# A change to a kernel

A Trainium2 kernel in Tile for eight cores. Each change is traced through the code before it is run; then its result is given, and at the end why.

## The inputs

From the reference program:

~~~python
D_MODEL = 1024
BATCH = 1
SEQ = 1024
DEPTH = 2
N_A = DEPTH // 2
N_B = DEPTH - N_A
N_HEADS = 16
HEAD_DIM = D_MODEL // N_HEADS
CONV_W = 31
FFN_DIM = 2816
FFN_CONV_W = 3
PLE_DIM = 256
Q_BLOCK = 128
LN_EPS = 1e-5
DN_ALPHA = (2.0 * DEPTH) ** 0.25
DN_BETA = (8.0 * DEPTH) ** -0.25
kernel_name = "yoco_conformer_stickbreaking_hybrid"
_drawn_inputs = setup_float32
def setup_float32(seed: int = 0) -> dict:
    key = jax.random.key(0)
    ks = jax.random.split(key, 32)
    D, F = D_MODEL, FFN_DIM
    def nrm(k, shape, scale):
        return jax.random.normal(k, shape, jnp.float32) * scale
    return {
        "x": nrm(ks[0], (BATCH, SEQ, D), 1.0),
        "p": nrm(ks[1], (DEPTH, BATCH, SEQ, PLE_DIM), 1.0),
        "a_pw1_w": nrm(ks[2], (N_A, D, 2 * D), D ** -0.5),
        "a_pw1_b": nrm(ks[3], (N_A, 2 * D), 0.02),
        "a_dw_w": nrm(ks[4], (N_A, CONV_W, D), CONV_W ** -0.5),
        "a_dw_b": nrm(ks[5], (N_A, D), 0.02),
        "a_ln_g": 1.0 + nrm(ks[6], (N_A, D), 0.02),
        "a_ln_b": nrm(ks[7], (N_A, D), 0.02),
        "a_pw2_w": nrm(ks[8], (N_A, D, D), D ** -0.5 * DN_BETA),
        "a_pw2_b": nrm(ks[9], (N_A, D), 0.02),
        "b_wq": nrm(ks[10], (N_B, D, D), D ** -0.5),
        "kv_wk": nrm(ks[11], (D, D), D ** -0.5),
        "kv_wv": nrm(ks[12], (D, D), D ** -0.5 * DN_BETA),
        "b_wo": nrm(ks[13], (N_B, D, D), D ** -0.5 * DN_BETA),
        "ln_mix_g": 1.0 + nrm(ks[14], (DEPTH, D), 0.02),
        "ln_mix_b": nrm(ks[15], (DEPTH, D), 0.02),
        "ffn_w_up": nrm(ks[16], (DEPTH, D, F), D ** -0.5),
        "ffn_w_gate": nrm(ks[17], (DEPTH, D, F), D ** -0.5),
        "ffn_conv_w": nrm(ks[18], (DEPTH, FFN_CONV_W, F), FFN_CONV_W ** -0.5),
        "ffn_conv_b": nrm(ks[19], (DEPTH, F), 0.02),
        "ffn_w_down": nrm(ks[20], (DEPTH, F, D), F ** -0.5 * DN_BETA),
        "ple_w_gate": nrm(ks[21], (DEPTH, D, D), D ** -0.5),
        "ple_w_proj": nrm(ks[22], (DEPTH, PLE_DIM, D), PLE_DIM ** -0.5 * DN_BETA),
        "ln_ffn_g": 1.0 + nrm(ks[23], (DEPTH, D), 0.02),
        "ln_ffn_b": nrm(ks[24], (DEPTH, D), 0.02),
    }
def setup_float32(seed=0):
    import zlib
    import numpy as np
    out = dict(_drawn_inputs(seed))
    spreads = {}
    factors = {'a_pw1_b': 8.0,
     'a_dw_b': 6.757,
     'a_ln_g': 62.629,
     'a_ln_b': 66.828,
     'a_pw2_b': 23.549,
     'ffn_conv_b': 8.0}
    for name, (base, spread) in spreads.items():
        noise = np.random.default_rng([zlib.crc32(name.encode()), seed]).standard_normal(out[name].shape)
        drawn = base * np.exp(spread * noise) if base else spread * noise
        out[name] = __import__('jax').numpy.asarray(drawn.astype(out[name].dtype))
    for name, factor in factors.items():
        out[name] = (out[name] * factor).astype(out[name].dtype)
    return out
def setup_inputs():
    return {k: jnp.asarray(v).astype(jnp.bfloat16) for k, v in setup_float32(0).items()}
~~~

## The kernel

This version passes the check below.

~~~python
import numpy as np
import ml_dtypes
import concourse.bass as bass
from concourse import mybir
BF = mybir.dt.bfloat16
F32 = mybir.dt.float32
F16 = mybir.dt.float16
ACTF = mybir.ActivationFunctionType
OP = mybir.AluOpType
ALPHA = float((2.0 * 2) ** 0.25)
EPS = 1e-5
MASKV = -60000.0
D = 1024
TAPS = 31
FS = 352
MW = (128, 128, 96)
def input_shard_spec():
    c8 = ("core_a", "core_b", "hbm")
    return {
        "a_dw_w": (None, None, c8),
        "a_dw_b": (None, c8),
        "b_wq": (None, None, c8),
        "kv_wk": (None, c8),
        "kv_wv": (None, c8),
        "ffn_w_up": (None, None, c8),
        "ffn_w_gate": (None, None, c8),
        "ffn_conv_w": (None, None, c8),
        "ffn_conv_b": (None, c8),
    }
def _constants():
    i = np.arange(128)
    ident = np.eye(128)
    negl = -(i[:, None] >= i[None, :]).astype(np.float64)
    negone = -np.ones((128, 128))
    mask = np.where(i[:, None] < i[None, :], 0.0, MASKV)
    mean = np.full((128, 128), 1.0 / D)
    ident2 = (i[:, None] % 64 == np.arange(64)[None, :]).astype(np.float64)
    cb = np.concatenate([ident, ident2, negl, negone, mask, mean], axis=1).astype(np.float32)
    pair = 0.5 * (i[:, None] % 64 == i[None, :] % 64)
    meanf = np.full((128, 128), 1.0 / D)
    neghalf = np.full((128, 64), -0.5)
    eps = np.concatenate([np.zeros((128, 1)), np.full((128, 1), EPS / 128)], axis=1)
    cf = np.concatenate([pair, meanf, neghalf, eps, np.ones((128, 128))], axis=1).astype(np.float32)
    return cb.astype(ml_dtypes.bfloat16), cf
def kernel(tc, ins, outs):
    nc = tc.nc
    G8 = [list(range(8))]
    out = outs[0]
    cb_np, cf_np = _constants()
    cb_d = nc.inline_tensor(cb_np, name="cst_b")
    cf_d = nc.inline_tensor(cf_np, name="cst_f")
    pid_sp = nc.sync.partition_id()
    pid_pl = nc.gpsimd.partition_id()
    with (
        tc.sbuf_pool(name="P", bufs=1) as P,
        tc.sbuf_pool(name="U", bufs=1) as U,
        tc.sbuf_pool(name="U2", bufs=1) as U2,
        tc.psum_pool(name="PS", bufs=1) as PS,
        tc.manual_schedule(),
    ):
        def big(name):
            return PS.tile([128, 2, 512], F32, name=name, tag="big", bufs=3, offset=0)
        def one(name):
            return PS.tile([128, 512], F32, name=name, tag="one", bufs=6, offset=0)
        def bank(name, i):
            return PS.tile([128, 512], F32, name=name, tag=f"b{i}", bufs=1, offset=i * 2048)
        def warm(n):
            ps = one(f"warm{len(warms)}")
            warms.append(ps)
            for k in range(n):
                nc.tensor.matmul(ps[:], pw1[:, 0, 0, :], x0T[0][:, 0, :], start=True, stop=True)
        warms = []
        def sm(name):
            return PS.tile([128, 512], F32, name=name, tag="sm", bufs=2, offset=12288)
        cb = P.tile([128, 704], BF, name="cb")
        cf = P.tile([128, 450], F32, name="cf")
        nc.sync.dma_start(out=cb[:, 0:192], in_=cb_d[:, 0:192])
        def sync_dep(ins, on):
            tc.add_manual_dep(
                ins.ins, on.ins.name, mybir.DependencyInfo(mybir.DependencyClass.Sync, mybir.DependencyReason.DATA)
            )
        bulk = []
        tick = P.tile([1, 8], F32, name="tick")
        def pace():
            return nc.gpsimd.memset(tick[:, 0:1], 0.0)
        def table(func):
            nc.scalar.activation(tick[:, 4:5], tick[:, 4:5], func)
        def load(out_ap, in_ap, after=None):
            d = nc.sync.dma_start(out=out_ap, in_=in_ap)
            if after is not None:
                sync_dep(d, after)
            if len(bulk) >= 3:
                sync_dep(d, bulk[-3])
            bulk.append(d)
        def load_xtok(h, q):
            if h == 0:
                t = U2.tile([128, 2, D], BF, name=f"xtok{h}{q}", offset=q * 4096)
            else:
                t = U.tile([128, 2, D], BF, name=f"xtok{h}{q}", offset=q * 4096)
            o = h * 512 + q * 256
            for a in range(2 if h + q == 0 else 1):
                n = 1 if h + q == 0 else 2
                nc.sync.dma_start(
                    out=t[:, a:a + n, :], in_=ins["x"][0, o + a * 128:o + (a + n) * 128, :].rearrange("(a p) d -> p a d", p=128)
                )
            return t
        x_tok = {}
        x_tok[0, 0] = load_xtok(0, 0)
        nc.vector.memset(tick[:], 0.0)
        vrow = P.tile([128, 128], BF, name="vrow")
        nc.vector.memset(vrow[:], 0.0)
        nc.scalar.dma_start(out=vrow[0:31, :], in_=ins["a_dw_w"][0])
        nc.scalar.dma_start(out=vrow[31:32, :], in_=ins["a_dw_b"][:, :])
        nc.gpsimd.dma_start(
            out=vrow[32:34, :], in_=ins["a_pw1_b"][0].rearrange("(s n) -> s n", s=2)[:, bass.ds(pid_pl * 128, 128)]
        )
        pw1 = U.tile([128, 8, 2, 128], BF, name="pw1", offset=36864)
        pw1src = ins["a_pw1_w"][0].rearrange("(k p) (s n) -> p k s n", p=128, s=2)
        x_tok[0, 1] = load_xtok(0, 1)
        for s in (1, 0):
            nc.sync.dma_start(out=pw1[:, :, s, :], in_=pw1src[:, :, s, bass.ds(pid_sp * 128, 128)])
        x_tok[1, 0] = load_xtok(1, 0)
        x_tok[1, 1] = load_xtok(1, 1)
        ident = cb[:, 0:128]
        ident2 = cb[:, 128:192]
        negl = cb[:, 192:320]
        negone = cb[:, 320:448]
        maskt = cb[:, 448:576]
        meanw = cb[:, 576:704]
        pairf = cf[:, 0:128]
        meanf = cf[:, 128:256]
        neghalf = cf[:, 256:320]
        epsf = cf[:, 320:322]
        onesf = cf[:, 322:450]
        x0T = []
        def load_xT(h):
            xT = P.tile([128, 8, 512], BF, name=f"x0T{h}", tag=f"XA{h}")
            for q in range(2):
                dst = xT[:, :, q * 256:(q + 1) * 256].rearrange("p (g k) (a t) -> p g k a t", g=2, a=2)
                pss = []
                for g in range(2):
                    ps = one(f"xtr{h}{q}{g}")
                    psb = ps[:].bitcast(BF).rearrange("p (k a t) -> p k a t", k=4, a=2)
                    pss.append(psb)
                for i in range(16):
                    g, k, a = (i // 4 % 2, i % 4, i // 8) if h + q == 0 else (i // 8, i % 4, i // 4 % 2)
                    kk = g * 4 + k
                    nc.tensor.transpose(pss[g][:, k, a, :], x_tok[h, q][:, a, kk * 128:(kk + 1) * 128], ident)
                for g in range(2):
                    psb = pss[g]
                    if g == 0:
                        last = nc.vector.tensor_copy(dst[:, g], psb)
                    else:
                        nc.scalar.copy(dst[:, g], psb)
            x0T.append(xT)
            return last
        load_xT(0)
        vT = P.tile([128, 80], F32, name="vT")
        def vtrans(rows, c0, n):
            ps = sm(f"vps{c0}")
            psb = ps[:].bitcast(BF)
            nc.tensor.transpose(psb[:, 0:128], rows[:], ident)
            nc.vector.tensor_copy(vT[:, c0:c0 + n], psb[:, 0:n])
        vtrans(vrow, 0, 34)
        dwb = vT[:, 31:32]
        ba = vT[:, 32:33]
        bg = vT[:, 33:34]
        lngT = vT[:, 58:66]
        lnbT = vT[:, 66:74]
        def cw(l, k, m):
            c = 34 + m * 6 + l * 3 + k
            return vT[0:MW[m], c:c + 1]
        def cbias(l, m):
            c = 52 + m * 2 + l
            return vT[0:MW[m], c:c + 1]
        diag = U2.tile([128, TAPS, 64], BF, name="diag", offset=8192)
        for a, b in ((0, 16), (16, TAPS)):
            nc.vector.tensor_tensor(
                diag[:, a:b, :], ident2.unsqueeze(1).to_broadcast([128, b - a, 64]),
                vT[:, a:b].unsqueeze(2).to_broadcast([128, b - a, 64]), OP.mult,
            )
        HGO = 8192 + 4096
        hg = U2.tile([128, 32 + 1024], BF, name="hg", offset=HGO)
        nc.vector.memset(hg[:, 0:32], 0.0)
        SGO = HGO + 2112
        def run(gen, n=None):
            while n is None or n > 0:
                if next(gen, done) is done:
                    return
                if n is not None:
                    n -= 1
        done = object()
        def glu(h):
            sg = U2.tile([128, 512], BF, name=f"sg{h}", tag="sg", offset=SGO)
            for s in (1, 0):
                ps = one(f"glu{h}{s}")
                for k in range(8):
                    nc.tensor.matmul(ps[:], pw1[:, k, s, :], x0T[h][:, k, :], start=(k == 0), stop=(k == 7))
                    if k == 3:
                        yield
                if s == 1:
                    nc.scalar.activation(sg[:], ps[:], ACTF.Sigmoid, bias=bg)
                yield
            nc.vector.scalar_tensor_tensor(
                hg[:, 32 + 512 * h:32 + 512 * h + 512], ps[:], ba, sg[:], op0=OP.add, op1=OP.mult
            )
        run(glu(0))
        load_xT(1)
        hsend = []
        for h in range(2):
            t = P.tile([128, 3, 512], BF, name=f"hsend{h}")
            nc.gpsimd.memset(t[96:128, 2, :], 0.0)
            hsend.append(t)
        vrow2 = P.tile([128, 128], BF, name="vrow2")
        nc.vector.memset(vrow2[:], 0.0)
        nc.gpsimd.dma_start(out=vrow2[24:32, :], in_=ins["a_ln_g"][0].rearrange("(k p) -> k p", p=128))
        nc.gpsimd.dma_start(out=vrow2[32:40, :], in_=ins["a_ln_b"][0].rearrange("(k p) -> k p", p=128))
        for m in range(3):
            r0 = m * 6
            nc.gpsimd.dma_start(
                out=vrow2[r0:r0 + 6, 0:MW[m]],
                in_=ins["ffn_conv_w"].rearrange("l k f -> (l k) f")[:, m * 128:m * 128 + MW[m]],
            )
            r1 = 18 + m * 2
            nc.gpsimd.dma_start(out=vrow2[r1:r1 + 2, 0:MW[m]], in_=ins["ffn_conv_b"][:, m * 128:m * 128 + MW[m]])
        def load_sq(name, src, tag, after=None):
            t = P.tile([128, 8, D], BF, name=name, tag=tag)
            v = src.rearrange("(k p) n -> p k n", p=128)
            for q in range(4):
                load(t[:, 2 * q:2 * q + 2, :], v[:, 2 * q:2 * q + 2, :], after if q == 0 else None)
            return t
        nc.sync.dma_start(out=cb[:, 192:704], in_=cb_d[:, 192:704])
        nc.sync.dma_start(out=cf[:], in_=cf_d[:, :])
        pw2b = U.tile([128, 512], BF, name="pw2b", offset=30720)
        for nh in range(2):
            nc.sync.dma_start(
                out=pw2b[nh * 64:nh * 64 + 64, :], in_=ins["a_pw2_b"][0, nh * 512:nh * 512 + 512].partition_broadcast(64)
            )
        xres = []
        for h in range(2):
            t = U.tile([128, 512], BF, name=f"xres{h}", offset=31744 + 1024 * h)
            for nh in range(2):
                nc.sync.dma_start(
                    out=t[nh * 64:nh * 64 + 64, :],
                    in_=ins["x"][0, bass.ds(pid_sp * 64 + h * 512, 64), nh * 512:nh * 512 + 512],
                )
            xres.append(t)
        pw2 = load_sq("pw2", ins["a_pw2_w"][0], "wsq")
        bc = {}
        def load_bc(nm):
            t = P.tile([128, 2, 512], BF, name=f"bc_{nm}")
            for nh in range(2):
                nc.sync.dma_start(
                    out=t[nh * 64:nh * 64 + 64], in_=ins[nm][:, nh * 512:nh * 512 + 512].partition_broadcast(64)
                )
            bc[nm] = t
        def load_ug(l, after=None):
            t = P.tile([128, 8, 2, FS], BF, name=f"wug{l}", tag="wug")
            for i, nm in enumerate(("ffn_w_gate", "ffn_w_up")):
                v = ins[nm][l].rearrange("(k p) f -> p k f", p=128)
                for q in range(2):
                    load(t[:, 4 * q:4 * q + 4, i, :], v[:, 4 * q:4 * q + 4, :], after if i + q == 0 else None)
            return t
        def load_plp(l, after=None):
            pj = P.tile([128, 2, D], BF, name=f"plp{l}", tag="plp")
            load(pj[:], ins["ple_w_proj"][l].rearrange("(k p) n -> p k n", p=128), after)
            return pj
        def load_wd(l, rs, after=None):
            ts = []
            for R in rs:
                t = U.tile([128, 3, D], BF, name=f"wd{l}_{R}", offset=R * 6144)
                base = R * FS
                load(
                    t[:, 0:2, :], ins["ffn_w_down"][l, base:base + 256, :].rearrange("(m p) n -> p m n", p=128),
                    after if R == rs[0] else None,
                )
                load(t[0:96, 2, :], ins["ffn_w_down"][l, base + 256:base + FS, :])
                ts.append(t)
            return ts
        load_bc("ln_mix_g")
        load_bc("ln_mix_b")
        ptok = U.tile([128, 2, 256], BF, name="ptok", offset=33792)
        for h in range(2):
            nc.sync.dma_start(
                out=ptok[h * 64:h * 64 + 64],
                in_=ins["p"][:, 0, bass.ds(pid_sp * 64 + h * 512, 64), :].rearrange("l t f -> t l f"),
            )
        r0 = []
        def make_r0():
            for h in range(2):
                t = P.tile([128, 512], F32, name=f"r0{h}", tag="r", bufs=2)
                nc.vector.scalar_tensor_tensor(t[:], xres[h][:], ALPHA, pw2b[:], op0=OP.mult, op1=OP.add)
                r0.append(t)
        convps, hc_i, xt_i, hs_i = {}, [], {}, {}
        def conv_pe(h):
            ps = [one(f"dw{h}{j}") for j in range(2)]
            convps[h] = ps
            for k in range(TAPS):
                o = 512 * h + k + 2
                j = k % 2
                for q in range(2):
                    c = q ^ j
                    nc.tensor.matmul(
                        ps[j][c * 64:c * 64 + 64, :], diag[q * 64:q * 64 + 64, k, :], hg[q * 64:q * 64 + 64, o:o + 512],
                        start=(k < 2), stop=(k >= TAPS - 2), skip_group_check=True,
                    )
                if j == 1:
                    yield
        def conv_fin(h):
            hc = P.tile([128, 512], BF, name=f"hc{h}", tag=f"asend{h}")
            ps = convps[h]
            cs = P.tile([128, 512], F32, name=f"cs{h}", tag="y", bufs=2)
            for a, b in ((64, 0), (0, 64)):
                if a == 0 or h == 1:
                    nc.scalar.activation(cs[a:a + 64], ps[1][b:b + 64, :], ACTF.Identity, bias=dwb[a:a + 64])
                else:
                    nc.vector.tensor_scalar(cs[a:a + 64], ps[1][b:b + 64, :], dwb[a:a + 64], None, OP.add)
            hc_i.append(nc.vector.tensor_tensor(hc[:], cs[:], ps[0][:], OP.add))
            return hc
        evs, sls = {}, {}
        def cln(h, src):
            pm = one(f"cm{h}")
            for k in range(8):
                nc.tensor.matmul(pm[:, 0:64], meanw, src[:, k, :], start=(k == 0), stop=(k == 7))
            mu = P.tile([128, 64], F32, name=f"cmu{h}", tag="cmu")
            nc.vector.tensor_copy(mu[:], pm[:, 0:64])
            xc = U.tile([128, 8, 64], BF, name=f"cxc{h}", tag="cxc", bufs=2, offset=40960)
            sq = U.tile([128, 8, 64], BF, name=f"csq{h}", tag="csq", offset=46080)
            mub = mu[:].unsqueeze(1).to_broadcast([128, 4, 64])
            for q in range(2):
                nc.vector.tensor_tensor(xc[:, 4 * q:4 * q + 4], src[:, 4 * q:4 * q + 4], mub, OP.subtract)
                nc.scalar.activation(sq[:, 4 * q:4 * q + 4], xc[:, 4 * q:4 * q + 4], ACTF.Square)
            yield
            pq = one(f"cq{h}")
            for k in range(8):
                nc.tensor.matmul(pq[0:64, 0:1], sq[:, k, :], meanw[:, 0:1], start=(k == 0), stop=(k == 7))
            v = P.tile([64, 1], F32, name=f"cvv{h}", tag="cvv")
            nc.vector.tensor_scalar(v[:], pq[0:64, 0:1], EPS, None, OP.add)
            rs = P.tile([64, 1], F32, name=f"crs{h}", tag="crs")
            nc.gpsimd.tensor_tensor(rs[:], v[:], neghalf[0:64, 0:1], OP.pow)
            yield
            dg = P.tile([64, 64], F32, name=f"cdg{h}", tag="cdg")
            nc.vector.tensor_scalar(dg[:], ident[0:64, 0:64], rs[:], None, OP.mult)
            pr = one(f"cr{h}")
            nc.tensor.matmul(pr[:, 0:64], onesf[0:64, :], dg[:], start=True, stop=True)
            xr = U.tile([128, 8, 64], BF, name=f"cxr{h}", tag="cxr", bufs=1, offset=43008)
            sl = U.tile([128, 8, 64], BF, name=f"csl{h}", tag="csl", bufs=2, offset=44032)
            half = lambda t, q: t[:, q * 4:q * 4 + 4]
            col4 = lambda v: v[:, 0:4].unsqueeze(2).to_broadcast([128, 4, 64])
            for q in (1, 0):
                nc.vector.tensor_tensor(
                    half(xr, q), half(xc, q), pr[:, 0:64].unsqueeze(1).to_broadcast([128, 4, 64]), OP.mult
                )
            nc.vector.tensor_tensor(half(xr, 0), half(xr, 0), col4(lngT), OP.mult)
            nc.vector.tensor_tensor(half(xr, 0), half(xr, 0), col4(lnbT), OP.add)
            for k in range(4, 8):
                nc.scalar.activation(sl[:, k, :], xr[:, k, :], ACTF.Silu, scale=lngT[:, k:k + 1], bias=lnbT[:, k:k + 1])
            nc.scalar.activation(half(sl, 0), half(xr, 0), ACTF.Silu)
            sls[h] = sl
            yield
        def tok_mm(ps, lhs, rhs, nk):
            for k in range(nk):
                for nh in range(2):
                    nc.tensor.matmul(
                        ps[nh * 64:nh * 64 + 64, :], lhs(k), rhs(k)[:, nh * 512:nh * 512 + 512],
                        start=(k == 0), stop=(k == nk - 1), skip_group_check=True,
                    )
                if k < nk - 1:
                    yield
        def tok_ln(nm, l, y, gname, bname):
            st = P.tile([128, 6], F32, name=f"st{nm}", tag="st", bufs=2)
            nc.vector.bn_stats(st[:], y[:])
            mv = P.tile([128, 2], F32, name=f"mv{nm}", tag="mv", bufs=2)
            nc.vector.bn_aggr(mv[:], st[:])
            yield
            pp = sm(f"pp{nm}")
            nc.tensor.matmul(pp[:, 0:2], onesf, epsf, start=True, stop=False)
            nc.tensor.matmul(pp[:, 0:2], pairf, mv[:], start=False, stop=True)
            dm = P.tile([128, 1], F32, name=f"dm{nm}", tag="dm", bufs=2)
            nc.vector.tensor_tensor(dm[:], mv[:, 0:1], pp[:, 0:1], OP.subtract)
            v = P.tile([128, 1], F32, name=f"v{nm}", tag="v", bufs=2)
            nc.vector.scalar_tensor_tensor(v[:], dm[:], dm[:], pp[:, 1:2], op0=OP.mult, op1=OP.add)
            rs = P.tile([128, 1], F32, name=f"rs{nm}", tag="rs", bufs=2)
            nc.gpsimd.tensor_tensor(rs[:], v[:], neghalf[:, 0:1], OP.pow)
            yg = P.tile([128, 512], F32, name=f"yg{nm}", tag="yg", bufs=2)
            nc.vector.scalar_tensor_tensor(yg[:], y[:], pp[:, 0:1], bc[gname][:, l, :], op0=OP.subtract, op1=OP.mult)
            yield
            xo = P.tile([128, 512], BF, name=f"xo{nm}", tag="xo", bufs=4)
            for q in range(2):
                nc.vector.scalar_tensor_tensor(
                    xo[:, q * 256:q * 256 + 256], yg[:, q * 256:q * 256 + 256], rs[:],
                    bc[bname][:, l, q * 256:q * 256 + 256], op0=OP.mult, op1=OP.add,
                )
            xos[nm] = xo
            yield
        xos = {}
        def to_T(nm, xo, h):
            ps = sm(f"tr{nm}")
            psb = ps[:].bitcast(BF)[:, 0:512].rearrange("p (f a t) -> p f a t", f=4, a=2)
            for f in range(4):
                nc.tensor.transpose(psb[:, f].rearrange("p a t -> p (a t)"), xo[:, f * 128:(f + 1) * 128], ident)
            xt = P.tile([128, 8, 64], BF, name=f"xt{nm}", tag=f"xt{h}")
            dst = xt[:].rearrange("p (a f) t -> p f a t", a=2)
            xt_i[nm] = nc.vector.tensor_copy(dst, psb)
            return xt
        def allgather(cc, sem, dst, src):
            inc = cc.remote_dma_broadcast_einops(dst[:], src[:], remote_sem=sem, repeat="R p k t -> S p k (R t)")
            cc.wait_inc(sem, inc, acquire=[dst[:]])
        def a2a(cc, sem, dst, src):
            inc = cc.remote_dma_broadcast_einops(
                dst[:], src[:], remote_sem=sem, rearrange="R p (S t) -> S p R t", sizes={"t": 64}
            )
            cc.wait_inc(sem, inc, acquire=[dst[:]])
        pend, hold, wtl = [], [False], [None]
        def tails(l, eng, wug):
            t = P.tile([128, 8, 192], BF, name=f"wtl{l}", tag="wtl")
            for o, n, c in ((0, 64, 256), (128, 32, 320)):
                dst = t[:, :, o:o + 2 * n].rearrange("p k (s c) -> p k s c", s=2)
                (eng.copy if eng is nc.scalar else eng.tensor_copy)(dst, wug[:, :, :, c:c + n])
            wtl[0] = t
        def flush(n=99):
            while pend and n > 0:
                pend.pop(0)()
                n -= 1
        def col(l, h, XT, wug, Gt):
            c0 = 2 + 512 * h
            def conv(m, M):
                t = [
                    U2.tile([128, 512], BF, name=f"t{j}_{l}{h}{m}", tag=f"t{j}", bufs=2, offset=6400 + 2048 * j)
                    for j in range(4)
                ]
                nc.scalar.activation(
                    t[0][0:M], Gt[0:M, m, c0 - 2:c0 + 510], ACTF.Identity, scale=cw(l, 0, m), bias=cbias(l, m)
                )
                for j in (1, 2):
                    nc.vector.scalar_tensor_tensor(
                        t[j][0:M], Gt[0:M, m, c0 - 2 + j:c0 + 510 + j], cw(l, j, m), t[j - 1][0:M],
                        op0=OP.mult, op1=OP.add,
                    )
                return t
            def silu(t, M):
                nc.scalar.activation(t[3][0:M], t[2][0:M], ACTF.Silu)
                return t[3][0:M]
            def whole(m):
                ps = [one(f"ug{l}{h}{m}{s}") for s in range(2)]
                t = []
                for s in range(2):
                    for k in range(8):
                        if k % 4 == 0 and not hold[0]:
                            flush()
                        nc.tensor.matmul(
                            ps[s][:], wug[:, k, s, m * 128:m * 128 + 128], XT[:, k, :], start=(k == 0), stop=(k == 7)
                        )
                        if k == 3 or k == 7 and s == 0:
                            yield
                def first():
                    nc.scalar.copy(Gt[:, m, c0:c0 + 512], ps[0][:])
                    t.extend(conv(m, 128))
                def second():
                    hs_i[l, h] = nc.vector.tensor_tensor(hsend[h][:, m, :], silu(t, 128), ps[1][:], OP.mult)
                pend.append(first)
                pend.extend(later)
                later[:] = [second]
            def rest():
                p4, p5 = one(f"ug{l}{h}4"), one(f"ug{l}{h}5")
                up = U2.tile([128, 512], BF, name=f"tu_{l}{h}", tag="t4", bufs=1, offset=14592)
                t = []
                if not hold[0]:
                    flush()
                for k in range(4):
                    for q in range(2):
                        nc.tensor.matmul(
                            p5[q * 64:q * 64 + 64, :], wtl[0][:, k + 4 * q, 128:192], XT[:, k + 4 * q, :],
                            start=(k == 0), stop=(k == 3), skip_group_check=True,
                        )
                yield
                for k in range(8):
                    if k % 4 == 0 and not hold[0]:
                        flush()
                    nc.tensor.matmul(p4[:], wtl[0][:, k, 0:128], XT[:, k, :], start=(k == 0), stop=(k == 7))
                    if k == 3:
                        yield
                def first():
                    nc.scalar.copy(Gt[0:64, 2, c0:c0 + 512], p4[0:64])
                    tm = [P.tile([128, 512], F32, name=f"tm{j}_{l}{h}", tag="tm", bufs=3) for j in range(2)]
                    for j in range(2):
                        nc.scalar.copy(tm[j][64:96], p5[32 * j:32 * j + 32])
                    nc.scalar.copy(up[0:64], p4[64:128])
                    nc.vector.tensor_tensor(Gt[64:96, 2, c0:c0 + 512], tm[0][64:96], p5[64:96], OP.add)
                    nc.vector.tensor_tensor(up[64:96], tm[1][64:96], p5[96:128], OP.add)
                def conv_rest():
                    t.extend(conv(2, 96))
                def second():
                    nc.vector.tensor_tensor(hsend[h][0:96, 2, :], silu(t, 96), up[0:96], OP.mult)
                pend.extend([first, conv_rest])
                later.append(second)
            later = []
            yield from rest()
            yield
            yield from whole(0)
            yield
            yield from whole(1)
            pend.extend(later)
            flush()
            yield
        def make_G(l):
            Gt = U2.tile([128, 3, 1028], BF, name=f"G{l}", offset=0)
            nc.vector.memset(Gt[:, :, 0:2], 0.0)
            return Gt
        def a2a_h(cc, sem, HT, h):
            inc = cc.remote_dma_broadcast_einops(
                HT[:].rearrange("p r m t -> p (r m) t"), hsend[h][:], remote_sem=sem,
                rearrange="R p m (S t) -> S p (R m) t", sizes={"t": 64},
            )
            cc.wait_inc(sem, inc, acquire=[HT[:]])
        pT = P.tile([128, 2, 2, 128], BF, name="pT")
        def make_pT():
            for l in range(2):
                ps = sm(f"pT{l}")
                psb = ps[:].bitcast(BF)[:, 0:256].rearrange("p (k t) -> p k t", k=2)
                for k in range(2):
                    nc.tensor.transpose(psb[:, k, :], ptok[:, l, k * 128:(k + 1) * 128], ident)
                nc.vector.tensor_copy(pT[:, l], psb)
        def ple_r(l, h, plg, plp):
            ps, pp = one(f"ple{l}{h}g"), one(f"ple{l}{h}p")
            yield from tok_mm(pp[:], lambda k: pT[:, l, k, h * 64:h * 64 + 64], lambda k: plp[:, k, :], 2)
            yield
            xa = P.tile([128, 512], F32, name=f"xa{l}{h}", tag="xa", bufs=2)
            nc.gpsimd.tensor_scalar(xa[:], xo[h][:], ALPHA, None, OP.mult)
            yield from tok_mm(ps[:], lambda k: xT[h][:, k, :], lambda k: plg[:, k, :], 8)
            yield
            th = P.tile([128, 512], F32, name=f"th{l}{h}", tag="th")
            nc.scalar.activation(th[:], ps[:], ACTF.Tanh, scale=0.5)
            nc.vector.scalar_tensor_tensor(th[:], th[:], 1.0, pp[:], op0=OP.add, op1=OP.mult)
            rr = P.tile([128, 512], F32, name=f"r{l}{h}", tag="r", bufs=2)
            nc.vector.scalar_tensor_tensor(rr[:], th[:], 0.5, xa[:], op0=OP.mult, op1=OP.add)
            r[h] = rr
        dnps = {}
        def down(l, h, HT, wd):
            ps = one(f"dn{l}{h}")
            for R in range(8):
                for m in range(3):
                    M = MW[m]
                    for nh in range(2):
                        nc.tensor.matmul(
                            ps[nh * 64:nh * 64 + 64, :], HT[0:M, R, m, :], wd[R][0:M, m, nh * 512:nh * 512 + 512],
                            start=(R == 0 and m == 0), stop=(R == 7 and m == 2), skip_group_check=True,
                        )
                if R < 7:
                    yield
            nm = "bd"[l] + str(h)
            add_res(nm, r[h], ps[:], h)
            ln[h] = tok_ln(nm, l, y[h], "ln_ffn_g", "ln_ffn_b")
            next(ln[h])
        def add_res(nm, r, ps, h):
            t = P.tile([128, 512], F32, name=f"y{nm}", tag="y", bufs=2)
            nc.vector.tensor_tensor(t[:], r[:], ps, OP.add)
            y[h] = t
        def mix(l, h, lhs, w, resid):
            ps = sm(f"mx{l}{h}")[:]
            o = 4 if l == 0 else 0
            yield from tok_mm(ps, lambda k: lhs((k + o) % 8), lambda k: w[:, (k + o) % 8, :], 8)
            nm = "ac"[l] + str(h)
            add_res(nm, resid[:], ps, h)
            ln[h] = tok_ln(nm, l, y[h], "ln_mix_g", "ln_mix_b")
            next(ln[h])
        def mid_ln(h):
            next(ln[h])
        def fin_ln(nm, h):
            next(ln[h])
            xo[h] = xos[nm]
        def gather(nm, h, sem, dst):
            xT[h] = to_T(nm, xo[h], h)
            allgather(cc, sem, dst, xT[h])
        xT, xo, r, ln, y = {}, {}, {}, {}, {}
        C1 = [P.tile([128, 8, 64], BF, name=f"C1{h}", tag=f"C{h}") for h in range(2)]
        X1 = [P.tile([128, 8, 512], BF, name=f"X1{h}", tag=f"XB{h}") for h in range(2)]
        with tc.collective(replica_groups=G8, shared_outs=[t[:] for t in C1 + X1], sems=4) as cc:
            s = cc.sems
            make_r0()
            run(conv_pe(0))
            hc = conv_fin(0)
            a2a(cc, s[0], C1[0], hc)
            plg = load_sq("plg0", ins["ple_w_gate"][0], "plg", after=pace())
            plp = load_plp(0)
            wug = load_ug(0)
            g = glu(1)
            run(g, 4)
            gc = cln(0, C1[0])
            next(gc)
            run(g)
            warm(6)
            g = conv_pe(1)
            run(g, 2)
            vtrans(vrow2, 34, 40)
            next(gc)
            run(g, 4)
            next(gc)
            run(g, 2)
            run(mix(0, 0, lambda k: sls[0][:, k, :], pw2, r0[0]))
            run(g)
            mid_ln(0)
            warm(7)
            fin_ln("a0", 0)
            hc = conv_fin(1)
            a2a(cc, s[1], C1[1], hc)
            gather("a0", 0, s[2], X1[0])
            wd = load_wd(0, range(3), after=pace())
            make_pT()
            tails(0, nc.scalar, wug)
            gp = ple_r(0, 0, plg, plp)
            gc = cln(1, C1[1])
            run(gp, 4)
            next(gc)
            run(gp, 6)
            next(gc)
            Gt = make_G(0)
            g = col(0, 0, X1[0], wug, Gt)
            hold[0] = True
            run(g, 1)
            next(gc)
            run(gp)
            run(g, 2)
            flush(1)
            run(g, 1)
            run(mix(0, 1, lambda k: sls[1][:, k, :], pw2, r0[1]))
            run(g, 2)
            mid_ln(1)
            fin_ln("a1", 1)
            run(g, 1)
            gp = ple_r(0, 1, plg, plp)
            run(gp, 2)
            gather("a1", 1, s[3], X1[1])
            hold[0] = False
            wd = wd + load_wd(0, range(3, 8), after=pace())
            load_bc("ln_ffn_g")
            load_bc("ln_ffn_b")
        HT = [P.tile([128, 8, 3, 64], BF, name=f"HT0{h}", tag=f"HT{h}") for h in range(2)]
        X2 = [P.tile([128, 8, 512], BF, name=f"X2{h}", tag=f"XA{h}") for h in range(2)]
        with tc.collective(replica_groups=G8, shared_outs=[t[:] for t in HT + X2], sems=4) as cc:
            s = cc.sems
            run(g)
            a2a_h(cc, s[0], HT[0], 0)
            run(col(0, 1, X1[1], wug, Gt))
            a2a_h(cc, s[1], HT[1], 1)
            sent = pace()
            wqkv = []
            for i, src in enumerate((ins["b_wq"][0], ins["kv_wk"], ins["kv_wv"])):
                t = P.tile([128, 8, 128], BF, name=f"wqkv{i}", tag="tm", bufs=3)
                load(t[:], src.rearrange("(k p) n -> p k n", p=128), sent)
                wqkv.append(t)
            run(down(0, 0, HT[0], wd))
            run(gp, 5)
            mid_ln(0)
            fin_ln("b0", 0)
            g = down(0, 1, HT[1], wd)
            run(gp, 3)
            run(g, 2)
            gather("b0", 0, s[2], X2[0])
            run(gp)
            wo = load_sq("wo", ins["b_wo"][0], "wsq", after=pace())
            run(g)
            uo = [0]
            def ut(shape, dt, name):
                n = int(np.prod(shape[1:])) * mybir.dt.size(dt)
                t = U.tile(shape, dt, name=name, offset=uo[0])
                uo[0] += (n + 63) // 64 * 64
                return t
            QT = ut([128, 1024], BF, "QT")
            KT = ut([128, 1024], BF, "KT")
            V = ut([128, 8, 128], BF, "V")
            SPB = uo[0]
            SB = SPB + 3 * 2048
            AB = SB + 2 * 2048
            WB = AB + 3 * 2048
            WB0 = WB + 8 * 2048
            def qk(h):
                for i in range(2):
                    ps = one(f"qk{h}{i}") if h == 0 else bank(f"qk{h}{i}", 4 + i)
                    for k in range(8):
                        nc.tensor.matmul(ps[:], wqkv[i][:, k, :], X2[h][:, k, :], start=(k == 0), stop=(k == 7))
                        if k in (1, 3, 5):
                            yield
                    o = (QT, KT)[i][:, 512 * h:512 * h + 512]
                    if h == 0:
                        nc.scalar.activation(o, ps[:], ACTF.Copy, scale=0.125 if i == 0 else 1.0)
                    elif i == 0:
                        nc.vector.tensor_scalar(o, ps[:], 0.125, None, OP.mult)
                    else:
                        nc.vector.tensor_copy(o, ps[:])
                    yield
            def vv(h):
                ps = sm(f"v{h}")
                for j in range(4):
                    for k in range(8):
                        nc.tensor.matmul(
                            ps[:, j * 128:(j + 1) * 128], X2[h][:, k, j * 128:(j + 1) * 128], wqkv[2][:, k, :],
                            start=(k == 0), stop=(k == 7),
                        )
                    if j < 3:
                        yield
                nc.vector.tensor_copy(V[:, 4 * h:4 * h + 4, :].rearrange("p a b -> p (a b)"), ps[:])
            Ws = {}
            def attn_sp(h):
                nj = 4 * (h + 1)
                zs, sps = {}, {}
                S = [None]
                def z_step(J):
                    c0 = max(0, 128 * J - 512 * h)
                    z = big(f"z{h}{J}")
                    for e in range(2):
                        nc.tensor.matmul(
                            z[:, e, c0:512], KT[e * 64:e * 64 + 64, J * 128:(J + 1) * 128],
                            QT[e * 64:e * 64 + 64, 512 * h + c0:512 * h + 512], start=True, stop=False,
                            skip_group_check=True,
                        )
                    if 128 * J >= 512 * h:
                        for e in range(2):
                            nc.tensor.matmul(z[:, e, c0:c0 + 128], ident, maskt, start=False, stop=False, skip_group_check=True)
                    sp = U.tile([128, 2, 512], BF, name=f"sp{h}{J}", tag="sp", bufs=3, offset=SPB)
                    nc.scalar.activation(sp[:, :, c0:512], z[:, :, c0:512], ACTF.Softplus)
                    zs[J], sps[J] = z, sp
                def n_step(J):
                    c0 = max(0, 128 * J - 512 * h)
                    N = 512 - c0
                    diagb = 128 * J >= 512 * h
                    cs = c0 + 128 if diagb else c0
                    z, sp = zs[J], sps[J]
                    Sp = S[0]
                    for e in range(2):
                        nc.tensor.matmul(z[:, e, c0:512], negl, sp[:, e, c0:512], start=False, stop=Sp is None, skip_group_check=True)
                    if Sp is not None:
                        for e in range(2):
                            nc.tensor.matmul(z[:, e, cs:512], negone, Sp[:, e, cs:512], start=False, stop=True, skip_group_check=True)
                    if J > 0:
                        Sn = U.tile([128, 2, 512], BF, name=f"S{h}{J}", tag="S", bufs=2, offset=SB)
                        if Sp is None:
                            nc.vector.tensor_copy(Sn[:, :, c0:512], sp[:, :, c0:512])
                        else:
                            if diagb:
                                nc.vector.tensor_copy(Sn[:, :, c0:cs], sp[:, :, c0:cs])
                            nc.vector.tensor_tensor(Sn[:, :, cs:512], Sp[:, :, cs:512], sp[:, :, cs:512], OP.add)
                        S[0] = Sn
                    if J < 2:
                        Ws[h, J] = z[:, :, c0:512]
                        return lambda: None
                    if h == 0:
                        W = U.tile([128, 2, N], F16, name=f"W{h}{J}", offset=WB0 + 512 * (3 - J) * (4 - J) // 2)
                    else:
                        W = U.tile([128, 2, N], F16, name=f"W{h}{J}", offset=WB + J * 2048)
                    Ws[h, J] = W[:]
                    nc.vector.tensor_copy(W[:, 0, :], z[:, 0, c0:512])
                    if h == 0 and J == 2:
                        nc.vector.tensor_copy(W[:, 1, :], z[:, 1, c0:512])
                        return lambda: table(ACTF.Exp)
                    def late():
                        if J == 2:
                            table(ACTF.Exp)
                        nc.scalar.copy(W[:, 1, :], z[:, 1, c0:512])
                    return late
                z_step(nj - 1)
                z_step(nj - 2)
                yield
                for J in range(nj - 1, -1, -1):
                    late = n_step(J)
                    if J >= 2:
                        z_step(J - 2)
                    late()
                    yield
            at, at_i = {}, []
            def attn_av(h):
                nj = 4 * (h + 1)
                av = sm(f"av{h}")
                for J in range(nj):
                    c0 = max(0, 128 * J - 512 * h)
                    a = U.tile([128, 2, 512], BF, name=f"a{h}{J}", tag="a", bufs=3, offset=AB)
                    nc.scalar.activation(a[:, :, c0:512], Ws[h, J], ACTF.Exp)
                    for e in range(2):
                        nc.tensor.matmul(
                            av[e * 64:e * 64 + 64, c0:512], V[:, J, e * 64:e * 64 + 64], a[:, e, c0:512],
                            start=(J == 0), stop=(J == nj - 1), skip_group_check=True,
                        )
                    yield
                o = P.tile([128, 512], BF, name=f"at{h}", tag=f"asend{h}")
                at_i.append(nc.vector.tensor_copy(o[:], av[:]))
                at[h] = o
            def mix1(h):
                xa = P.tile([128, 512], F32, name=f"xm{h}", tag="xa", bufs=2)
                nc.gpsimd.tensor_scalar(xa[:], xo[h][:], ALPHA, None, OP.mult)
                return mix(1, h, lambda k: C2[h][:, k, :], wo, xa)
            g = qk(0)
            table(ACTF.Softplus)
            run(g, 3)
            mid_ln(1)
            run(g)
            fin_ln("b1", 1)
            gs = attn_sp(0)
            gv = vv(0)
            gather("b1", 1, s[3], X2[1])
            wug = load_ug(1, after=pace())
        C2 = [P.tile([128, 8, 64], BF, name=f"C2{h}", tag=f"C{h}") for h in range(2)]
        X3 = [P.tile([128, 8, 512], BF, name=f"X3{h}", tag=f"XB{h}") for h in range(2)]
        with tc.collective(replica_groups=G8, shared_outs=[t[:] for t in C2 + X3], sems=4) as cc:
            s = cc.sems
            run(gv, 1)
            next(gs)
            run(gv, 1)
            next(gs)
            run(gv, 1)
            next(gs)
            run(gv)
            run(gs)
            g = qk(1)
            run(g, 4)
            ga = attn_av(0)
            run(ga, 1)
            run(g)
            run(ga)
            a2a(cc, s[0], C2[0], at[0])
            plg = load_sq("plg1", ins["ple_w_gate"][1], "plg", after=at_i[0])
            plp = load_plp(1)
            tails(1, nc.gpsimd, wug)
            gs = attn_sp(1)
            gm = mix1(0)
            gv = vv(1)
            next(gs)
            next(gs)
            for _ in range(4):
                next(gs)
                run(gm, 2)
            next(gs)
            next(gs)
            mid_ln(0)
            run(gv, 1)
            next(gs)
            fin_ln("c0", 0)
            run(gv, 1)
            run(gs)
            run(gv, 1)
            gather("c0", 0, s[2], X3[0])
            run(gv)
            ga = attn_av(1)
            gp = ple_r(1, 0, plg, plp)
            for _ in range(4):
                run(ga, 1)
                run(gp, 2)
            Gt = make_G(1)
            g = col(1, 0, X3[0], wug, Gt)
            hold[0] = True
            run(gp, 2)
            run(ga, 1)
            run(g, 1)
            run(ga)
            a2a(cc, s[1], C2[1], at[1])
            wd = load_wd(1, range(8), after=pace())
            run(gp)
            run(g, 2)
            flush(1)
            run(g, 1)
            table(ACTF.Silu)
            run(mix1(1))
            run(g, 2)
            mid_ln(1)
            fin_ln("c1", 1)
            run(g, 2)
            gather("c1", 1, s[3], X3[1])
            hold[0] = False
        HT = [P.tile([128, 8, 3, 64], BF, name=f"HT1{h}", tag=f"HT{h}") for h in range(2)]
        OUT = [P.tile([128, 8, 512], BF, name=f"OUT{h}", tag=t) for h, t in ((0, "XA0"), (1, "XA1"), (2, "XB0"))]
        with tc.collective(replica_groups=G8, shared_outs=[t[:] for t in HT + OUT], sems=5) as cc:
            s = cc.sems
            def store(eng, dst, h, f0, n):
                for nh in range(2):
                    c = nh * 512 + f0
                    eng.dma_start(
                        out=out[0, h * 512:(h + 1) * 512, c:c + n].rearrange("(r t) f -> t r f", t=64),
                        in_=dst[nh * 64:nh * 64 + 64, :, 0:n],
                    )
            def finish_whole(h):
                inc = cc.remote_dma_broadcast_einops(OUT[h][:], xo[h][:], remote_sem=s[2], repeat="R p f -> S p R f")
                cc.wait_inc(s[2], inc, acquire=[OUT[h][:]])
                store(nc.sync, OUT[h], h, 0, 512)
            def finish_split(h):
                incs = []
                for q in range(2):
                    incs.append(cc.remote_dma_broadcast_einops(
                        OUT[1 + q][:, :, 0:256], xo[h][:, q * 256:q * 256 + 256], remote_sem=s[3 + q],
                        repeat="R p f -> S p R f",
                    ))
                for q in range(2):
                    cc.wait_inc(s[3 + q], incs[q], acquire=[OUT[1 + q][:, :, 0:256]])
                    store((nc.sync, nc.scalar)[q], OUT[1 + q], h, q * 256, 256)
            run(g)
            a2a_h(cc, s[0], HT[0], 0)
            run(ple_r(1, 1, plg, plp))
            run(col(1, 1, X3[1], wug, Gt))
            a2a_h(cc, s[1], HT[1], 1)
            run(down(1, 0, HT[0], wd))
            g = down(1, 1, HT[1], wd)
            run(g, 2)
            mid_ln(0)
            fin_ln("d0", 0)
            finish_whole(0)
            run(g)
            mid_ln(1)
            fin_ln("d1", 1)
            finish_split(1)
~~~

## The check

Each version is built for the chip and then run in the instruction-level simulator with its race detector on. The run must end, and the outputs must be finite and agree with the reference within bounds. A version can fail by a data race, a semaphore race, a deadlock, NaN or inf, wrong values, a read of memory that it has not written, or a refusal by the build. The simulator fills memory that was never written with NaN and refuses most reads of bytes that still belong to an earlier tile. Tile gives a tile its slot at its first write; tiles of one tag take their slots in the order in which the code first writes them, while other ready work may be reordered; a deadlock over slots is found when the kernel is built.

## Change 1, to the kernel above

~~~diff
--- before.py
+++ after.py
@@ -2,6 +2,7 @@
 import ml_dtypes
 import concourse.bass as bass
 from concourse import mybir
+from concourse.replica_groups import CoreAddress, get_dma_mask_from_physical, logical_to_physical_core_id
 BF = mybir.dt.bfloat16
 F32 = mybir.dt.float32
 F16 = mybir.dt.float16
@@ -876,19 +877,27 @@
                         out=out[0, h * 512:(h + 1) * 512, c:c + n].rearrange("(r t) f -> t r f", t=64),
                         in_=dst[nh * 64:nh * 64 + 64, :, 0:n],
                     )
+            def to_rank0(sem, dst, src):
+                for arm in tc.SwitchCoreId([mybir.EngineType.Pool]):
+                    first = arm.logical - arm.logical % 8
+                    phys = [logical_to_physical_core_id(first + r, arm.node_id_4) for r in range(8)]
+                    masks = [get_dma_mask_from_physical(phys[r], phys[0]) for r in range(1, 8)]
+                    me = arm.logical % 8
+                    if me:
+                        to = CoreAddress.from_physical(phys[0])
+                        cc.remote_dma(
+                            dst[:, me, :], src, remote_sem=sem, pid=to.pnc, routing_id=to.rid, dma_engine_mask=masks[me - 1]
+                        )
+                    else:
+                        cc.wait_inc(sem, sum(m.bit_count() for m in masks), acquire=[dst])
             def finish_whole(h):
-                inc = cc.remote_dma_broadcast_einops(OUT[h][:], xo[h][:], remote_sem=s[2], repeat="R p f -> S p R f")
-                cc.wait_inc(s[2], inc, acquire=[OUT[h][:]])
+                nc.gpsimd.tensor_copy(OUT[h][:, 0, :], xo[h][:])
+                to_rank0(s[2], OUT[h][:], xo[h][:])
                 store(nc.sync, OUT[h], h, 0, 512)
             def finish_split(h):
-                incs = []
                 for q in range(2):
-                    incs.append(cc.remote_dma_broadcast_einops(
-                        OUT[1 + q][:, :, 0:256], xo[h][:, q * 256:q * 256 + 256], remote_sem=s[3 + q],
-                        repeat="R p f -> S p R f",
-                    ))
-                for q in range(2):
-                    cc.wait_inc(s[3 + q], incs[q], acquire=[OUT[1 + q][:, :, 0:256]])
+                    nc.gpsimd.tensor_copy(OUT[1 + q][:, 0, 0:256], xo[h][:, q * 256:q * 256 + 256])
+                    to_rank0(s[3 + q], OUT[1 + q][:, :, 0:256], xo[h][:, q * 256:q * 256 + 256])
                     store((nc.sync, nc.scalar)[q], OUT[1 + q], h, q * 256, 256)
             run(g)
             a2a_h(cc, s[0], HT[0], 0)
~~~

### Trace

**Step 1. The diff in order.**
- Import hunk: adds `CoreAddress`, `get_dma_mask_from_physical`, `logical_to_physical_core_id`. No buffer changes.
- New `to_rank0(sem, dst, src)`: a Pool switch over core ids. Arms with `me` 1 to 7 send `src` to slot `dst[:, me, :]` of rank 0. The arm with `me` 0 waits on `sem` and acquires `dst`.
- `finish_whole`: the broadcast and wait on `s[2]` become a Pool copy into `OUT[h][:, 0, :]` plus `to_rank0`. The store line stays.
- `finish_split`: two broadcasts and two waits on `s[3]`, `s[4]` become, per `q`, a Pool copy, `to_rank0` and the unchanged store.
- Buffers touched: `OUT[0]`, `OUT[1]`, `OUT[2]` (tags XA0, XA1, XB0) and `xo[0]`, `xo[1]`. No PSUM bank.

**Step 2. New Pool copies.** `nc.gpsimd.tensor_copy(OUT[h][:, 0, :], xo[h][:])` has shape [128, 512] on both sides, bf16 to bf16, SBUF to SBUF. For the split it is [128, 256] on both sides. The Trainium skill's GPSIMD page forbids PSUM to this engine and lists `tensor_copy` among its operations; neither operand is in PSUM, so the operands are legal. `xo[h]` is written in `tok_ln` by two VectorE instructions before `fin_ln` binds it, and Tile orders the cross-engine read. On rank 0 the copy gives slot 0 the correct rows, since rank 0's own tokens are r = 0. On rank 5 the same line puts rank 5's tokens in slot 0 of rank 5's own `OUT`. That is a fact for Step 6.

**Step 3. Do the local copy and the remote writes overlap?** At rank 0 the copy touches column block 0 and the senders touch blocks 1 to 7. For `OUT[0]` each block is 512 elements, 1024 bytes per partition, so block 0 is bytes 0 to 1023 and block 1 begins at 1024. For `OUT[1 + q][:, me, 0:256]`, a block still has a stride of 1024 bytes with 512 written. The areas are disjoint, and no write-write race appears here.

Could a sender land on rank 0 before the earlier tile there is finished? XB0 was `X3[0]`, and `run(g)` in this last collective still reads it. `shared_outs=[t[:] for t in HT + OUT]` still names all three OUT tiles, so the collective's readiness protocol covers the same destinations as before. The lowering of `cc.remote_dma` against that protocol is left out; nothing printed shows it bypassing the protocol.

**Step 4. Semaphore counts.** Take `finish_whole`, sem `s[2]`. Rank 1 uses `masks[0]`, rank 4 uses `masks[3]`, rank 7 uses `masks[6]`; each was computed from `phys[r]` to `phys[0]`. Rank 0 computes the same seven and waits for `sum(m.bit_count() for m in masks)`. If each engine in a mask contributes one increment, the total is exactly the sum and is reached only when all seven have landed. The Trainium skill's DMA page says each participating engine posts a strongly ordered +1 after its data, which matches a full-sum wait; it does not describe this remote call's mask, so the unit rests on an unseen line. `s[2]`, `s[3]`, `s[4]` serve one exchange each, so no other increment can satisfy a wait. `sems=5` covers index 4.

**Step 5. Can it hang?** Ranks 1 to 7 issue sends and call no `wait_inc` in this function. Rank 0 waits for seven sends that depend on each sender's `xo` and not on rank 0's wait. In `finish_split` rank 0 finishes `q = 0` before its Pool moves to `q = 1`, while senders proceed independently. No cycle appears. The removed waits on ranks 1 to 7 leave those ranks with no arrival to wait for.

**Step 6. What do ranks 1 to 7 store?** The stores are outside the switch:
`store(nc.sync, OUT[h], h, 0, 512)`
and its source is `in_=dst[nh * 64:nh * 64 + 64, :, 0:n]`, which covers all eight r blocks.

First case, rank 1, `h = 0`: written under the name `OUT[0]` on this core is block 0, by the Pool copy. Does anything write blocks 1 to 7 there? The send is addressed by `to = CoreAddress.from_physical(phys[0])`, so rank 1's send of block 1 lands in rank 0's memory and not its own. No sender has rank 1 as target. Blocks 1 to 7 of `OUT[0]` on rank 1 therefore have no write at all.

Middle case, rank 4: the same, with blocks 1 to 7 unwritten, including block 4. Last case, rank 7: the same.

What lies there? Tag XA0 was `x0T0`, then `X2[0]`, an [128, 8, 512] bf16 tile of the same 8192 bytes per partition. The bytes of blocks 1 to 7 still hold `X2[0]`, a layer-1 gather. The store then makes a DMA read 7 × 1024 = 7168 bytes per partition that belong to an earlier tile, on seven cores. The check states that the simulator refuses such a read.

**Step 7. Does a printed line excuse the read?** The stores carry no condition on the core id; `store` is called after the `for arm` loop in both functions. The acquire `acquire=[dst]` stands only in the `else` branch, for `me` 0. `shared_outs` declares the tiles as destinations but moves no bytes. Whether the collective's entry marks the whole tile as this tile's data on every core is an unseen builder matter; even then no value would have arrived.

**Step 8. The split stores.** For `h = 1`, `OUT[1]` and `OUT[2]` repeat the case: block 0, columns 0:256 is written locally, and blocks 1 to 7 on ranks 1 to 7 are not. They would expose `X2[1]` and `X3[0]` bytes. Columns 256:512 are unread by `n = 256`, which closes that part.

**Step 9. Consequence for values.** Should the read go through, each rank other than 0 puts its own tokens in rows 0 to 63 of a half and old activations elsewhere in its `out`. Whether outputs of those ranks are compared is not printed. Rank 0's output would be right. Thus F is possible only if the stale read is accepted and all ranks are compared; a pass needs the read tolerated and only rank 0 compared.

**Step 10. Weighing.** The copies, slot ranges and counts hold as far as printed lines reach. The unconditional stores on ranks 1 to 7 read seven eighths of `OUT[0]` without any writer on every schedule, so this fault is met first, at `finish_whole(0)`. A refused read of an earlier tile's bytes is the forecast, with wrong values second and a pass resting on rank 0 alone being judged.

Verdict before the run: it reads memory that it has not written, or goes out of bounds (chance of passing: 23 in 100).

### Result

The version read memory that it had not written, or went out of bounds.

~~~text
concourse.bass_interp.WorkerFailure: Worker process crashed during simulation: 2 (exit code 1), 3 (exit code 1), 4 (exit code 1), 5 (exit code 1), 6 (exit code 1), 7 (exit code 1), 8 (exit code 1)
Worker 2 raised RuntimeError: Attempt to read data for sbuf tensor OUT0_1708 (id: 246) accessed memory that's potentially conflicting with
- X20_800 (line 640, id: 100)
(The other workers' errors are in this exception's `raised`, and on stderr.)
~~~

## Trying a fix

Step 6 found it: Worker 2, likely rank 1, reads `OUT0` bytes still belonging to `X20`; workers 3 to 8 also fail. Step 8's split stores have the same fault. The repair keeps the gather and puts every full store behind the wait in the `me` 0 arm, on its Pool engine.

~~~diff
--- before.py
+++ after.py
@@ -878,5 +878,5 @@
                         in_=dst[nh * 64:nh * 64 + 64, :, 0:n],
                     )
-            def to_rank0(sem, dst, src):
+            def to_rank0(sem, dst, src, h, f0, n):
                 for arm in tc.SwitchCoreId([mybir.EngineType.Pool]):
                     first = arm.logical - arm.logical % 8
@@ -891,13 +891,12 @@
                     else:
                         cc.wait_inc(sem, sum(m.bit_count() for m in masks), acquire=[dst])
+                        store(nc.gpsimd, dst, h, f0, n)
             def finish_whole(h):
                 nc.gpsimd.tensor_copy(OUT[h][:, 0, :], xo[h][:])
-                to_rank0(s[2], OUT[h][:], xo[h][:])
-                store(nc.sync, OUT[h], h, 0, 512)
+                to_rank0(s[2], OUT[h][:], xo[h][:], h, 0, 512)
             def finish_split(h):
                 for q in range(2):
                     nc.gpsimd.tensor_copy(OUT[1 + q][:, 0, 0:256], xo[h][:, q * 256:q * 256 + 256])
-                    to_rank0(s[3 + q], OUT[1 + q][:, :, 0:256], xo[h][:, q * 256:q * 256 + 256])
-                    store((nc.sync, nc.scalar)[q], OUT[1 + q], h, q * 256, 256)
+                    to_rank0(s[3 + q], OUT[1 + q][:, :, 0:256], xo[h][:, q * 256:q * 256 + 256], h, q * 256, 256)
             run(g)
             a2a_h(cc, s[0], HT[0], 0)
~~~

Only rank 0 now reads the gathered blocks, and each store waits for its arm's count, so the stale reads are gone. Pool on rank 0 may wait there, but the peers' sends need nothing that it issues later. The main risk is that ranks 1 to 7 leave `out` unwritten: a check of every rank's output would fail. The mask's increment unit is a second unseen point. Chance of passing: 62 in 100.

The patched version passed the check.

The run confirms that moving the stores behind rank 0's wait removes the refused reads, and that the check accepts ranks 1 to 7 storing nothing; the patched version was not run on a chip. The patch cures the fault. It gives up the SP and Activation queues, so rank 0's Pool waits before its `h = 1` work. Outside the arm, the Pool copies still fill block 0 unread on ranks 1 to 7.

## Why change 1 failed

The deciding rule, refusal of bytes that belong to an earlier tile, is stated in the check. The kernel before the change was protected by `repeat="R p f -> S p R f"`, which filled all eight blocks on every core. Waiting alone could not replace it: a declared count moves no data. A chip would store old activations into those ranks' `out`; whether anyone uses that `out` is not printed.

The trace in hindsight. Step 6 decided it, and Step 8 holds for the split stores.

Step 5 is false of the failing version in "rank 0 finishes `q = 0` before its Pool moves to `q = 1`": `wait_inc` holds no engine here, and later accesses to the acquired buffer wait. In the patched version those accesses include Pool's own stores, so its queue does wait there, with no cycle.

Step 4 left the increment unit of `remote_dma` to an unseen line, and Step 3 its readiness protocol; the patched version keeps the sends and the wait, and its run shows no fault there. Step 7's doubt about collective entry is settled: the tile was not excused. Step 9's doubt is partly settled: ranks 1 to 7 store nothing in the patched version, so the check does not need their stores.

To carry over. When a broadcast to all cores becomes a send to one core, check every unconditional reader of the destination, here the final stores: on the other cores it must be skipped or read only bytes that something on that core or sent to it still writes, since a declared wait brings no data to them.
